# A change to a kernel

A Trainium2 kernel in raw Bass. Each change is traced through the code before it is run; then its result is given, and at the end why.

## The inputs

From the reference program:

~~~python
D_MODEL = 1024
BATCH = 1
SEQ = 256
DEPTH = 2
N_EVEN = (DEPTH + 1) // 2
N_ODD = DEPTH // 2
DN_ALPHA = (2.0 * DEPTH) ** 0.25
DN_BETA = (8.0 * DEPTH) ** -0.25
LN_EPS = 1e-5
NEG = -1e30
Q_BLOCK = 128
GM_WIDTH = D_MODEL // 2
GM_GROUPS = 4
GM_GROUP_DIM = GM_WIDTH // GM_GROUPS
GM_CHUNK = 128
MLA_HEADS = 8
MLA_NOPE = 64
MLA_ROPE = 32
MLA_V = 64
MLA_Q_RANK = D_MODEL // 4
MLA_KV_RANK = D_MODEL // 8
ROPE_BASE = 10000.0
AB_IN = 2 * GM_WIDTH + MLA_Q_RANK + MLA_KV_RANK + MLA_ROPE
AB_MIX = GM_WIDTH + MLA_HEADS * MLA_V
AB_SPLITS = (GM_WIDTH, 2 * GM_WIDTH, 2 * GM_WIDTH + MLA_Q_RANK,
             2 * GM_WIDTH + MLA_Q_RANK + MLA_KV_RANK)
NSA_HEADS = 16
NSA_GROUPS = 2
NSA_HPG = NSA_HEADS // NSA_GROUPS
NSA_DH = 64
NSA_CMP_LEN = 32
NSA_CMP_STRIDE = 16
NSA_CMP_HIDDEN = 256
NSA_SEL_LEN = 64
NSA_TOPK = 8
NSA_SEL_QBLOCK = 64
NSA_WINDOW = 512
NSA_BRANCHES = 3
NSA_KV = NSA_GROUPS * NSA_DH
C_MIX = NSA_HEADS * NSA_DH
NSA_FORCE = 1e4
MOE_GROUPS = 4
TOP_K = 2
def setup_inputs(seed=0):
    out = dict(first_inputs(seed))
    for name, value in second_inputs(seed + 1).items():
        if name != "x":
            out[name + "_2"] = value
    return out
def setup_inputs(seed=0):
    import zlib
    import numpy as np
    out = dict(_drawn_inputs(seed))
    spreads = {}
    factors = {'ab_gm_ln_b': 3.218,
     'ab_mla_q_norm': 4.335,
     'c_gate_b': 2.726,
     'mlstm_b_i_2': 45.608,
     'mlstm_norm_w_2': 3.019,
     'norm_xattn_w_2': 8.0,
     'norm_mem_w_2': 3.113,
     'norm_final_w_2': 8.411}
    for name, (base, spread) in spreads.items():
        noise = np.random.default_rng([zlib.crc32(name.encode()), seed]).standard_normal(out[name].shape)
        drawn = base * np.exp(spread * noise) if base else spread * noise
        out[name] = __import__('jax').numpy.asarray(drawn.astype(out[name].dtype))
    for name, factor in factors.items():
        out[name] = (out[name] * factor).astype(out[name].dtype)
    return out
~~~

## The kernel

This version passes the check below. Parts that the changes do not touch are left out, as marked.

~~~python
import math
from contextlib import ExitStack
import numpy as np
import concourse.bass as bass
from concourse import mybir
F32 = mybir.dt.float32
F32R = mybir.dt.float32r
I32 = mybir.dt.int32
U32 = mybir.dt.uint32
ALU = mybir.AluOpType
ACT = mybir.ActivationFunctionType
AX_X = mybir.AxisListType.X
P = 128
TOK = 256
TT = TOK // P
D = 1024
KD = D // P
# ... lines 18 to 24 left out
RMS_EPS = 1e-6
class Signal:
    def __init__(self, sem):
        self.sem, self.count, self.base = sem, 0, 0
    def up(self, n=1):
        self.count += n
        return self.sem, n
    def at(self, n):
        assert n > 0
        return self.sem, self.base + n
    def now(self):
        return self.sem, self.count
class WeightRing:
# ... lines 38 to 54 left out
    def next(self, src, split=False):
# ... lines 56 to 63 left out
    def take(self, pe, src):
        tile = self.next(src)
        pe.wait_ge(*tile.landed)
        return tile.whole
class Tile:
# ... lines 69 to 74 left out
    def round_high(self, act):
# ... lines 76 to 78 left out
        self.ring.nc.scalar.activation(self.high, self.whole, ACT.Copy).then_inc(self.ring.high_ready, 1)
    def leave_low(self, dve):
        dve.wait_ge(self.ring.high_ready, self.s + 1)
        self.ring.nc.vector.tensor_tensor(self.low, self.whole, self.high.bitcast(F32), ALU.subtract).then_inc(self.ring.split_ready, 1)
# ... lines 83 to 91 left out
    return nc.tensor.matmul(out, ll, rh, start=False, stop=stop)
def k_tiles(w):
    return w.rearrange("(k p) n -> p k n", p=P)
class Core:
    def __init__(self, nc, ctx):
        self.nc, self.ctx = nc, ctx
        self.signals = {}
        self.order = []
        self.ended = 0
        self.own_products = 0
        self.names = {}
    def sb(self, name, shape, dt=F32, ctx=None):
        times = self.names[name] = self.names.get(name, 0) + 1
        return (ctx or self.ctx).enter_context(
            self.nc.sbuf_tensor(name if times == 1 else f"{name}_{times}", shape, dt))
    def sb_twice(self, name, shape, ctx=None):
# ... lines 108 to 112 left out
    def new_sem(self, name):
        return self.ctx.enter_context(self.nc.semaphore(name))
    def sig(self, name):
        if name not in self.signals:
            self.signals[name] = Signal(self.new_sem(name))
        return self.signals[name]
    def link(self, eng, ins):
# ... lines 120 to 122 left out
        eng.wait_ge(*s.now())
    def dve(self, ins):
        self.link(self.nc.vector, ins)
    def act(self, ins):
# ... lines 127 to 133 stand in the diff
        @self.block.tensor
        def _(pe):
            pe.drain().then_inc(*s.up())
# ... lines 137 to 152 stand in the diff
    nc = c.nc
    c.ident = c.sb("ident", [P, P])
    c.tri01 = c.sb("tri01", [P, P])
    c.ones = c.sb("ones", [P, P])
    c.S, c.S_rounded = c.sb_twice("scores", [P, 2, 8, TOK])
    c.PT, c.PT_rounded = c.sb_twice("probs_turned", [P, 2, 512])
    c.diag = c.PT[:, :, :].rearrange("p j (t n) -> p j t n", n=P)[:, :, 0:TT]
    c.scaled = c.S[:, :, :, :].rearrange("p a b t -> p (a b t)")[:, 0:TT * D].rearrange("p (t d) -> p t d", d=D)
    c.neg_max, c.row_sum = c.sb("neg_max", [P, 2, 8]), c.sb("row_sum", [P, 2, 8])
    c.recip = c.sb("recip", [P, 8])
    c.stats, c.rstd = c.sb("norm_stats", [P, 4, 8, 2]), c.sb("norm_rstd", [P, 4, 8, 1])
    c.var, c.newton = c.sb("norm_var", [P, 4, 8, 1]), c.sb("norm_newton", [P, 8, 1])
    c.bn = c.sb("norm_parts", [P, 8, 2, 6])
    c.gain, c.bias = c.sb("gain", [P, D]), c.sb("bias", [P, D])
    c.mask = c.sb("mask", [P, TOK])
    c.x = c.sb("x", [P, TT, D])
    c.xT, xl = c.sb_twice("xT", [P, KD, TOK])
    c.spare_x, c.xh = c.sb_twice("xT_high", [P, KD, TOK])
    c.xl = xl
    c.xs = (c.xh[:, :, :], xl[:, :, :])
    c.psum = c.ctx.enter_context(nc.psum_tensor("psum", [P, 8, 512], F32))
# ... lines 174 to 188 left out
    def _(act):
        act.dma_start(c.x[:, :, :], c.arg["x"][0].rearrange("(t p) d -> p t d", p=P)).then_inc(*x_landed.up(16))
        act.wait_ge(*x_landed.now())
# ... lines 192 to 195 left out
    def _(pool):
        for dst, src in items:
            pool.dma_start(dst, src, allow_slow_non_contiguous=True).then_inc(*landed.up(16))
def load_params(c, items):
    landed = c.sig("params_landed")
    @c.block.scalar
    def _(act):
        for dst, src in items:
            act.dma_start(dst, src, allow_slow_non_contiguous=True).then_inc(*landed.up(16))
        act.wait_ge(*landed.now())
def bcast(v, n=P):
    return v.partition_broadcast(n)
def transpose_stage(c, groups, join=True, before=None):
    nc = c.nc
    turned, copied = c.sig("blocks_turned"), {"act": c.sig("turned_copied_act"), "dve": c.sig("turned_copied_dve"),
                                              "both": c.sig("turned_split")}
    high = c.sig("turned_high")
    @c.block.tensor
    def _(pe):
        for g, (ins, dst, who) in enumerate(groups):
# ... lines 216 to 222 left out
            last.then_inc(*turned.up())
    def copies(eng, name, copy):
        for g, (ins, dst, who) in enumerate(groups):
# ... lines 226 to 233 left out
            eng.wait_ge(*turned.at(g + 1))
            copy(dst, src).then_inc(*copied[name].up())
    @c.block.scalar
    def _(act):
        copies(act, "act", lambda d, s: nc.scalar.activation(d, s, ACT.Copy))
    @c.block.vector
    def _(dve):
        copies(dve, "dve", nc.vector.tensor_copy)
    if join:
        c.join()
def split_copy(c, name, eng, dst, src, ready, high, done):
    hi, lo = dst
    if name == "act":
        eng.wait_ge(*ready)
        c.nc.scalar.activation(hi, src, ACT.Copy).then_inc(*high.up())
    else:
        done_now = done.up()
        eng.wait_ge(high.sem, high.base + done.count - done.base)
        c.nc.vector.tensor_tensor(lo, src, hi.bitcast(F32), ALU.subtract).then_inc(*done_now)
def rows_to_columns(c, src, dst, n, join=True):
# ... lines 254 to 263 left out
def norm_stage(c, items, join=True, done=None):
    nc = c.nc
    stats = c.stats
# ... lines 267 to 269 left out
        for j, it in enumerate(items):
# ... lines 271 to 281 left out
                    nc.vector.tensor_tensor_reduce(it["dst"][:, i, :], s, s, 1.0 / w, 0.0, ALU.mult,
                                                   ALU.add, m[:, i, 1:2])
            dve.drain()
            nc.vector.tensor_scalar(c.var[:, j, 0:n, :], m[:, 0:n, 1:2], it["eps"], None, ALU.add).then_inc(*have_stats.up())
    @c.block.scalar
    def _(act):
        for j, it in enumerate(items):
            n = it["src"].shape[1]
            act.wait_ge(*have_stats.at(j + 1))
            nc.scalar.activation(c.rstd[:, j, 0:n, :], c.var[:, j, 0:n, :], ACT.Sqrt).then_inc(*have_rstd.up())
    @c.block.vector
    def _(dve):
        for j, it in enumerate(items):
            if it["kind"] == "ln":
                for i in range(it["src"].shape[1]):
                    nc.vector.scalar_tensor_tensor(it["dst"][:, i, :], it["src"][:, i, :], stats[:, j, i, 0:1],
                                                   it["gain"], ALU.subtract, ALU.mult)
        for j, it in enumerate(items):
# ... lines 300 to 305 left out
                    last = nc.vector.scalar_tensor_tensor(dst, dst, r, it["bias"], ALU.mult, ALU.add)
# ... lines 307 to 309 left out
                    last = nc.vector.scalar_tensor_tensor(dst, src, r, it["gain"], ALU.mult, ALU.mult)
# ... lines 311 to 315 left out
def inverse_root(c, r, v, h):
    nc = c.nc
    nc.vector.drain()
    c.dve(nc.vector.reciprocal(r, r))
    c.dve(nc.vector.tensor_tensor(h, r, r, ALU.mult))
    c.dve(nc.vector.tensor_tensor(h, h, v, ALU.mult))
    c.dve(nc.vector.tensor_scalar(h, h, -0.5, 1.5, ALU.mult, ALU.add))
    c.dve(nc.vector.tensor_tensor(r, r, h, ALU.mult))
def rms_scales(c, j, src, gain, y, landed):
    nc = c.nc
    summed, rooted, ready = c.sig(f"squares_summed_{j}"), c.sig(f"rms_root_{j}"), c.sig(f"rms_diagonal_{j}")
    ss, var, r = c.stats[:, j, 0:TT, 0:1], c.var[:, j, 0:TT, :], c.rstd[:, j, 0:TT, :]
    @c.block.scalar
    def _(act):
        if landed is not None:
            act.wait_ge(*landed)
        for t in range(TT):
            junk = c.psum[:, 4 * j + 2 * t:4 * j + 2 * t + 2, :].rearrange("p a b -> p (a b)")
            nc.scalar.activation(junk, src[:, t, :], ACT.Square, accum_out=c.stats[:, j, t, 0:1])
        act.drain().then_inc(*summed.up())
    @c.block.vector
    def _(dve):
        if landed is not None:
            dve.wait_ge(*landed)
        for t in range(TT):
            nc.vector.tensor_tensor(y[:, t, :], src[:, t, :], gain, ALU.mult)
        dve.wait_ge(*summed.now())
        nc.vector.tensor_scalar(var, ss, 1.0 / D, RMS_EPS, ALU.mult, ALU.add).then_inc(*rooted.up())
    @c.block.scalar
    def _(act):
        act.wait_ge(*rooted.now())
        nc.scalar.activation(r, var, ACT.Sqrt).then_inc(*rooted.up())
    @c.block.vector
    def _(dve):
        dve.wait_ge(*rooted.now())
        inverse_root(c, r, var, c.newton[:, 0:TT, :])
        for t in range(TT):
            nc.vector.tensor_scalar(c.diag[:, j, t, :], c.ident[:, :], c.rstd[:, j, t, :], None, ALU.mult)
        dve.drain().then_inc(*ready.up())
def rms_columns(c, parts, join=True):
    nc = c.nc
    turned, high, done = c.sig("rms_turned"), c.sig("rms_high"), c.sig("rms_split")
# ... lines 358 to 360 left out
    def _(pe):
        for g, (j, y, dst, k0, t) in enumerate(groups):
            pe.wait_ge(*c.sig(f"rms_diagonal_{j}").now())
            for i in range(4):
                last = nc.tensor.matmul(c.psum[:, bank(g), i * P:(i + 1) * P], y[:, t, (k0 + i) * P:(k0 + i + 1) * P],
                                        c.diag[:, j, t, :], start=True, stop=True)
            last.then_inc(*turned.up())
    def copies(eng, which, copy):
        for g, (j, y, dst, k0, t) in enumerate(groups):
            at = lambda d: d[:, k0:k0 + 4, t * P:(t + 1) * P]
            result = c.psum[:, bank(g), :].rearrange("p (k t) -> p k t", k=4)
            if isinstance(dst, tuple):
                split_copy(c, ("act", "dve")[which], eng, tuple(at(d) for d in dst), result, turned.at(g + 1), high, done)
            elif g % 2 == which:
                eng.wait_ge(*turned.at(g + 1))
                copy(at(dst), result)
    @c.block.scalar
    def _(act):
        copies(act, 0, lambda d, s: nc.scalar.activation(d, s, ACT.Copy))
    @c.block.vector
    def _(dve):
        copies(dve, 1, nc.vector.tensor_copy)
# ... lines 383 to 386 left out
        self.xT, self.w, self.n0, self.width, self.who, self.take = xT, w, n0, width, who, take
# ... lines 388 to 392 left out
        src = k_tiles(self.w)[:, :, self.n0:self.n0 + self.width]
# ... lines 394 to 396 left out
        self.ready = (c.ring.used, self.tiles[-1].n + 1)
# ... lines 398 to 432 left out
class Own:
    def __init__(self, fill, who, take):
        self.fill, self.who, self.take, self.tiles = fill, who, take, []
    def claim(self, c):
        c.own_products += 1
        self.ready = (c.sig("own_products").sem, c.own_products)
# ... lines 439 to 444 left out
        self.who, self.run = who, run
def split(eng, name, tiles):
    for tile in tiles:
        if tile.s is not None and name not in tile.split_by:
# ... lines 449 to 457 left out
    def _(act):
        split(act, "act", tiles)
    @c.block.vector
    def _(dve):
        split(dve, "dve", tiles)
def projection(c, jobs, join=True, then=None):
    taken = {"act": c.sig("results_taken_act"), "dve": c.sig("results_taken_dve")}
    order, jobs = jobs, [x for x in jobs if not isinstance(x, Step)]
# ... lines 466 to 468 left out
    def _(pe):
        for j, job in enumerate(jobs):
            if j >= 4:
                w0 = jobs[j - 4].who
                pe.wait_ge(*taken[w0].at(sum(x.who == w0 for x in jobs[:j - 3])))
            job.multiply(c, pe, j % 4)
    def takes(eng, name):
        for job in order:
# ... lines 477 to 483 left out
            if job.who == name:
                eng.wait_ge(*job.ready)
                job.take(job.out(c, j % 4)).then_inc(*taken[name].up())
    @c.block.scalar
    def _(act):
        takes(act, "act")
    @c.block.vector
    def _(dve):
        takes(dve, "dve")
    if join:
# ... lines 494 to 504 stand in the diff
    probs, turned, copied = c.sig("probs_ready"), c.sig("probs_turned"), c.sig("turned_probs_copied")
    pv_group, written = c.sig("pv_group_done"), c.sig("outputs_written")
    kts = [t + 1 if causal else TT for t, _ in batches]
    quads = n // 4
    units = [(j, h) for j in range(len(batches)) for h in range(quads)]
    groups, of_unit = [], []
    for u, (j, h) in enumerate(units):
# ... lines 512 to 519 left out
    def _(pe):
        def scores(u):
            (j, h), nk = units[u], kts[units[u][0]] * P
            t, b = batches[j]
            if u >= 2:
                pe.wait_ge(*scaled.at(u - 1))
# ... lines 526 to 529 left out
        def turn(g):
# ... lines 531 to 537 left out
            last.then_inc(*turned.up())
# ... lines 539 to 563 left out
    def _(act):
        def exps(u, part):
            j, h = units[u]
            nk, parts = kts[j] * P, len(of_unit[u])
# ... lines 568 to 578 left out
        for u in range(len(units)):
            mine = of_unit[u]
            more = len(of_unit[u + 1]) if gated is None and u + 1 < len(units) else 0
            for x, g in enumerate(mine):
                act.wait_ge(*turned.at(g + 1))
                if g >= PTS:
                    act.wait_ge(*pv_group.at(g - PTS + 1))
                nc.scalar.activation(PT[g % PTS], c.psum[:, 4 + g % 2, :], ACT.Copy).then_inc(*copied.up())
# ... lines 587 to 591 left out
    def _(dve):
        def finish(u):
# ... lines 594 to 606 left out
            o = c.psum[:, 6 + u % 2, 0:4 * dv]
            dst = out(t, b)[:, 4 * h:4 * h + 4, :]
            if paired:
                rr = rr.rearrange("p (a b) -> p b a", a=2).unsqueeze(3).broadcast_to([P, 2, 2, dv])
                o = o.rearrange("p (b a d) -> p b a d", a=2, d=dv)
                dst = dst.rearrange("p (b a) d -> p b a d", a=2)
            else:
                rr = rr.unsqueeze(2).broadcast_to([P, 4, dv])
                o = o.rearrange("p (b d) -> p b d", d=dv)
# ... lines 616 to 622 stand in the diff
                dve.wait_ge(*turned.at(last_group[u - 4]))
            sc = c.psum[:, 2 * (u % 2):2 * (u % 2) + 2, :].rearrange("p a (b k) -> p (a b) k", b=2)[:, :, 0:nk]
            dst = S[:, u % 4, :, 0:nk]
            if gated is not None and nk == TOK:
                for i in range(4):
                    last = nc.vector.tensor_tensor_reduce(dst[:, i, :], sc[:, i, :], gated[0](t, nk)[:, i, :], scale, 0.0,
                                                          ALU.mult, ALU.add, row_sum[:, u % 4, i:i + 1])
                dve.drain().then_inc(*scaled.up())
                dve.wait_ge(*scaled.now())
                dve.drain().then_inc(*probs.up(len(of_unit[u])))
            elif gated is not None:
                nc.vector.scalar_tensor_tensor(dst, sc, scale, gated[0](t, nk), ALU.mult, ALU.mult).then_inc(*scaled.up())
                dve.wait_ge(*scaled.now())
                nc.vector.tensor_reduce(row_sum[:, u % 4, :], dst, AX_X, ALU.add).then_inc(*probs.up(len(of_unit[u])))
            elif signs[u] < 0:
                for i in range(4):
                    nc.vector.tensor_tensor_reduce(dst[:, i, :], sc[:, i, :], bias(t, h, nk)[:, i, :], -scale, 3e38,
                                                   ALU.add, ALU.min, neg_max[:, u % 4, i:i + 1])
                dve.drain().then_inc(*scaled.up())
                maxed.up()
                dve.drain().then_inc(maxed.sem, 1)
            else:
                if bias is None:
                    nc.vector.tensor_scalar(dst, sc, scale, None, ALU.mult).then_inc(*scaled.up())
                else:
# ... lines 648 to 659 stand in the diff
MLA_H, MLA_NOPE, MLA_ROPE, MLA_V = 8, 64, 32, 64
MLA_QK = MLA_NOPE + MLA_ROPE
MLA_QR, MLA_KVR = 256, 128
ROPE_BASE = 10000.0
def causal_bias(c):
    def bias(t, h, nk):
        m = c.mask[:, TOK - nk:TOK]
        return m.unsqueeze(1).broadcast_to([P, 4, nk])
# ... lines 668 to 673 left out
def post_norm(c, columns=True):
# ... lines 675 to 677 left out
    def _(dve):
        dve.wait_ge(*landed)
    norm_stage(c, [dict(src=c.x[:, :, :], dst=c.x[:, :, :], kind="ln", eps=LN_EPS, gain=c.gain[:, :],
                        bias=c.bias[:, :])], join=False, done=done)
# ... lines 682 to 697 left out
def ab_mixer(c, cat, ctx, ahead):
    nc, arg = c.nc, c.arg
    sb = lambda name, shape, dt=F32: c.sb("ab_" + name, shape, dt, ctx)
    half = MLA_ROPE // 2
    u, v = sb("u", [P, TT, GM_W]), sb("v", [P, TT, GM_W])
    low = sb("low", [P, TT, MLA_QR + MLA_KVR + MLA_ROPE])
# ... lines 704 to 738 left out
    def _(dve):
# ... lines 740 to 742 left out
        dve.wait_ge(*c.sig("mixer_params_landed").now())
# ... lines 744 to 760 left out
    def _(act):
        act.wait_ge(*angles.at(1))
        nc.scalar.activation(trig[:, :, :, :], ang[:, :, :, :], ACT.Sin)
    ws_turned, ws_masked = c.sig("spatial_turned"), c.sig("spatial_masked")
    @c.block.tensor
    def _(pe):
        ws = c.ring.take(pe, arg["ab_gm_ws"][0].rearrange("g t s -> t g s"))
        for g in range(GM_G):
            last = nc.tensor.transpose(c.psum[:, 0, g * P:(g + 1) * P], ws[:, g, :], c.ident[:, :])
        last.then_inc(c.ring.used, 1)
        c.ws_tile = c.ring.tiles
    @c.block.vector
    def _(dve):
        dve.wait_ge(c.ring.used, c.ws_tile)
        nc.vector.tensor_tensor(wsT[:, :, :], c.psum[:, 0, :].rearrange("p (g t) -> p g t", g=GM_G),
                                c.tri01[:, :].unsqueeze(1).broadcast_to([P, GM_G, P]), ALU.mult)
    norm_stage(c, [
        dict(src=v[:, :, :], dst=v[:, :, :], kind="ln", eps=LN_EPS, gain=gm_g[:, :], bias=gm_b[:, :]),
        dict(src=low[:, :, 0:MLA_QR], dst=lown[:, :, 0:MLA_QR], kind="rms", eps=LN_EPS, gain=low_g[:, 0:MLA_QR], bias=None),
        dict(src=low[:, :, MLA_QR:MLA_QR + MLA_KVR], dst=lown[:, :, MLA_QR:], kind="rms", eps=LN_EPS,
             gain=low_g[:, MLA_QR:], bias=None)])
    rows_to_columns(c, lown, lowT, 3)
    mixed = c.sig("spatial_mixed")
    @c.block.tensor
    def _(pe):
        for t in range(TT):
            for g in range(GM_G):
                last = nc.tensor.matmul(c.psum[:, t, g * P:(g + 1) * P], wsT[:, g, :], v[:, t, g * P:(g + 1) * P],
                                        start=True, stop=True)
            last.then_inc(*mixed.up())
    @c.block.vector
    def _(dve):
        for t in range(TT):
            dve.wait_ge(*mixed.at(t + 1))
            for g in range(GM_G):
                s = slice(g * P, (g + 1) * P)
                nc.vector.scalar_tensor_tensor(cat[:, t, s], c.psum[:, t, s], bs[:, g:g + 1], u[:, t, s],
                                               ALU.add, ALU.mult)
# ... lines 799 to 827 left out
    attention(c, [(t, 0) for t in range(TT)], MLA_H, MLA_V, ahead=ahead(),
              q=lambda t, b, i: qT[0:MLA_QK, i, t * P:(t + 1) * P], k=lambda b, i, nk: kT[0:MLA_QK, i, 0:nk],
              v=lambda b, i, s: vrow[:, s, i * MLA_V:i * MLA_V + P],
              out=lambda t, b: cat[:, t, GM_W:].rearrange("p (h d) -> p h d", h=MLA_H),
              scale=MLA_QK ** -0.5, bias=causal_bias(c), paired=False)
NSA_H, NSA_G, NSA_D = 16, 2, 64
# ... lines 834 to 841 left out
    sb = lambda name, shape, dt=F32: c.sb("c_" + name, shape, dt, ctx)
# ... lines 843 to 879 left out
    at = lambda i: C_MIX + i * NSA_KV
    def spread(i, copy):
        def take(r):
            for g in range(NSA_G):
                for a in range(2):
                    last = copy(kvT[a * 64:(a + 1) * 64, i, g, :], r[g * 64:(g + 1) * 64, 0, :])
            return last
        return take
    parts = (c.xh[:, :, :], input_lows[:, :, :].rearrange("p t (k s) -> p (t k) s", s=TOK))
    high = c.sig("input_high")
# ... lines 890 to 950 left out
    def _(act):
        act.wait_ge(c.ring.used, c.cmp_tile)
        for i in range(2):
            last = nc.scalar.activation(hid[:, i], c.psum[:, 2 * i:2 * i + 2, 0:NSA_G * NCMP], ACT.Gelu_apprx_tanh)
        act.drain().then_inc(*squashed.up())
        act.wait_ge(*built.at(3))
        nc.scalar.activation(gates[:, :, :], gates[:, :, :], ACT.Sigmoid)
    @c.block.vector
    def _(dve):
        dve.wait_ge(*compressed.at(3))
        nc.vector.tensor_copy(kc[0:64, :], c.psum[0:64, 4, 0:NSA_G * NCMP])
        nc.vector.tensor_copy(kc[64:128, :], c.psum[64:128, 5, 0:NSA_G * NCMP])
        for g in range(NSA_G):
            nc.vector.tensor_copy(vc[:, g, :], c.psum[0:NCMP, 6 + g, 0:NSA_D])
# ... lines 965 to 996 left out
    def _(act):
        act.wait_ge(*in_exp.at(1))
        nc.scalar.activation(sc[:, :, :, :], sc[:, :, :, :], ACT.Exp).then_inc(*exped.up())
    turned, copied, out_ready, taken = c.sig("cmp_turned"), c.sig("cmp_copied"), c.sig("cmp_out"), c.sig("cmp_taken")
# ... lines 1001 to 1035 left out
        at = (branch + 1) * 16 + g * 8 + 4 * h
# ... lines 1037 to 1039 left out
        at = slice(g * 512 + h * 256, g * 512 + (h + 1) * 256)
# ... lines 1041 to 1043 left out
    attention(c, [(t, (branch, g)) for g in range(NSA_G) for branch in range(2) for t in (1, 0)], NSA_HPG, NSA_D,
              q=lambda t, b, i: qT[(i % 2) * 64:(i % 2) * 64 + 64, b[1] * 4 + i // 2, t * P:(t + 1) * P],
              k=lambda b, i, nk: kvT[(i % 2) * 64:(i % 2) * 64 + 64, branches[b[0]][0], b[1], 0:nk],
              v=lambda b, i, s: branches[b[0]][1][:, s, b[1] * NSA_D:b[1] * NSA_D + P],
              out=lambda t, b: branches[b[0]][2][:, t, b[1] * 512:(b[1] + 1) * 512].rearrange("p (h d) -> p h d", h=8),
              scale=NSA_D ** -0.5, bias=causal_bias(c), ahead=ahead(), weight=gate, then=add)
# ... lines 1050 to 1099 left out
        high, low = ring.high(s0 + tile - p0, 2, D), ring.low(tile, 2, D)
# ... lines 1101 to 1198 left out
    ready = c.sig("router_logits")
# ... lines 1200 to 1209 left out
    def _(dve):
        dve.wait_ge(*c.sig("router_params_landed").now())
        dve.wait_ge(*ready.at(1))
        if again is not None:
            m = again.shape[2]
            nc.vector.tensor_tensor(again, c.psum[:, 0:TT, 0:m], br[:, 0:m].unsqueeze(1).broadcast_to([P, TT, m]), ALU.add)
        c.dve(nc.vector.tensor_tensor(logits, c.psum[:, 0:TT, 0:n], br.unsqueeze(1).broadcast_to([P, TT, n]), ALU.add))
# ... lines 1217 to 1227 left out
        self.xh, self.xl = parts[:, 0], parts[:, 1]
# ... lines 1229 to 1231 left out
        self.window_low, self.turned = c.sig("window_low_ready"), c.sig("hidden_turned")
# ... lines 1233 to 1247 left out
    def up(self, j):
        return self.gate(j) + 1
# ... lines 1250 to 1257 left out
        psum = c.psum
# ... lines 1259 to 1272 left out
        def third(j, between=None):
# ... lines 1274 to 1311 left out
        before = q - HIGHS if q >= HIGHS else q - HIGHS + 3 * self.chunks - self.per
# ... lines 1313 to 1321 left out
        last = self.chunks - 1
# ... lines 1323 to 1384 left out
        psum = c.psum
# ... lines 1386 to 1436 left out
        made = c.psum[:, 4:8, :].rearrange("p b (m t) -> p (b m) t", m=2)
# ... lines 1438 to 1451 left out
    def half(self, signal, h, i):
        first = 2 * self.chunks * i + self.base[signal] + 1
        return signal.sem, h + first
SLOTS = 2 * TOK
# ... lines 1456 to 1474 left out
        self.gate_made, self.rows_taken, self.turned = c.sig("small_gate_made"), c.sig("small_rows_taken"), c.sig("small_turned")
# ... lines 1476 to 1502 left out
        psum, (high, low) = self.c.psum, self.parts(x, a)
# ... lines 1504 to 1518 left out
        nc, psum = self.c.nc, self.c.psum
# ... lines 1520 to 1529 left out
        nc, psum = self.c.nc, self.c.psum
# ... lines 1531 to 1541 left out
        nc, psum = self.c.nc, self.c.psum
# ... lines 1543 to 1553 left out
        nc, psum = self.c.nc, self.c.psum
# ... lines 1555 to 1683 left out
        made = c.psum[:, 4 + 2 * ((n - 1) % 2):6 + 2 * ((n - 1) % 2), :].rearrange("p b (k s) -> p (b k) s", k=4)
# ... lines 1685 to 1695 left out
    high, low = flat(1), flat(2)
    rounded = c.sig("rows_high")
    @c.block.scalar
    def _(act):
        nc.scalar.activation(high, rows, ACT.Copy).then_inc(*rounded.up())
    @c.block.vector
    def _(dve):
        dve.wait_ge(*rounded.now())
        nc.vector.tensor_tensor(low, rows, high.bitcast(F32), ALU.subtract).then_inc(*c.sig("rows_split").up())
    return high, low
def sparse_experts(c, n, chunks, unroll, narrow, rows, oh, pw, gate, up, down, outT, alpha, ctx, params=(), meanwhile=None):
    nc, ring = c.nc, c.ring
    width = SLOTS + TOK
    ahead = chunks == 1
    sb = lambda name, shape, dt=F32: c.sb("e_" + name, shape, dt, ctx)
# ... lines 1711 to 1739 left out
    def _(pool):
        c.pool(nc.gpsimd.iota(iota_i, pattern=[[1, SLOTS]], base=0, channel_multiplier=0))
        nc.gpsimd.tensor_copy(iota, iota_i).then_inc(*iotas.up())
        nc.gpsimd.memset(xg[:, :, SLOTS:], 0.0)
# ... lines 1744 to 1819 left out
    def _(act):
        act.wait_ge(*spread_turned.now())
        nc.scalar.activation(spread[:, 0:2, :].rearrange("p s t -> p (s t)"), c.psum[:, 6, :], ACT.Copy).then_inc(spread_act.sem, 1)
        for k in range(1, KD, 2):
            act.wait_ge(*gathered.at(k + 1))
            nc.scalar.activation(xg[:, k, 0:SLOTS], c.psum[:, k, :], ACT.Copy)
# ... lines 1826 to 1855 left out
        sem, count = full(tile)
# ... lines 1857 to 1876 left out
        def _(pe):
            small.tensor(pe)
        @c.block.scalar
        def _(act):
            small.scalar(act)
        @c.block.vector
        def _(dve):
            small.vector(dve)
# ... lines 1885 to 1887 left out
        def _(pe):
            for e in range(n):
                by_width(pe, 0, e, lambda w: way.tensor(pe, e, lambda: pe.wait_ge(*nth(written, e, 0, 0)), spare) if w == narrow
                         else way.wide_tensor(pe, e, wide_x, spare))
# ... lines 1892 to 1928 left out
    mixed, slots_turned = c.sig("experts_mixed"), c.sig("slots_turned")
# ... lines 1930 to 1959 left out
    def _(act):
        for g in range(2 * (SLOTS // P)):
            s, h = g // 2, g % 2
            act.wait_ge(*slots_turned.at(g + 1))
            nc.scalar.activation(rows_high[:, s, h, :], c.psum[:, 4 + g % 4, :], ACT.Copy, scale=slot_w[:, s:s + 1]).then_inc(*slots_high.up())
# ... lines 1965 to 1986 left out
    def _(pool):
        c.nc.gpsimd.memset(wr[:, :, n:], 0.0).then_inc(*c.sig("router_padded").up())
    return wr, br
def route_hier(c, layer, params, ctx):
# ... lines 1991 to 2006 left out
    def _(pool):
        nc.gpsimd.iota(iota_i[:, :], pattern=[[1, 8]], base=0, channel_multiplier=0).then_inc(*iotas.up())
    @c.block.vector
    def _(dve):
        nc.vector.memset(g8[:, :, :], -3e38)
        dve.wait_ge(*iotas.now())
        nc.vector.tensor_copy(iota[:, :], iota_i[:, :])
        dve.drain()
# ... lines 2015 to 2049 left out
    def _(act):
        act.wait_ge(*c.sig("router_centred").at(1))
        nc.scalar.activation(eg[:, :, :], eg[:, :, :], ACT.Exp)
        nc.scalar.activation(behind[:, :, :], behind[:, :, :], ACT.Exp)
        act.drain().then_inc(*exped.up())
# ... lines 2055 to 2078 left out
ML_H, ML_D, FX_H, FX_D = 4, 64, 8, 64
ML_W, CF_W, FX_W = ML_H * ML_D, D // 4, FX_H * FX_D
ML_K, CF_K = 4, 31
# ... lines 2082 to 2094 left out
def adopt(jobs, claims):
    jobs = [x for x in jobs if isinstance(x, Job)]
    assert [(x.n0, x.width) for x in jobs] == [(x.n0, x.width) for x in claims]
    for job, other in zip(jobs, claims):
        job.tiles, job.kt, job.per, job.ready = other.tiles, other.kt, other.per, other.ready
def hybrid_buffers(c, layer, ctx):
    arg = c.arg
    sb = lambda name, shape, dt=F32: c.sb(f"h{layer}_" + name, shape, dt, ctx)
# ... lines 2103 to 2112 stand in the diff
    vo = sb("vo", [P, TT, 2 * ML_W])
    fq, fk, fv = sb("fq", [P, FX_H // 2, TOK]), sb("fk", [P, FX_H // 2, TOK]), sb("fv", [P, TT, FX_W + FX_D])
    gates, gb = sb("gates", [P, TT, 2 * ML_H + FX_H]), sb("gb", [P, 2 * ML_H + FX_H])
    norm_w, ln_w, ln_b = sb("norm_w", [P, ML_W]), sb("ln_w", [P, CF_W]), sb("ln_b", [P, CF_W])
    NH = ML_H + FX_H
    lf, ab, F, A = (sb(x, [P, TT, NH]) for x in ("lf", "ab", "F", "A"))
    dm = sb("dm", [P, ML_H * 3 * P])
    df = sb("df", [P, FX_H * 3 * P])
# ... lines 2121 to 2132 left out
def hybrid_mixer(c, layer, cat, buffers, claims, ahead):
    nc, arg = c.nc, c.arg
    NT, NH = 2 * ML_W // P, ML_H + FX_H
    qk_in, qk, cf_in, cf, sg, mw, mb, cw, cb, vo, fq, fk, fv, \
        gates, gb, norm_w, ln_w, ln_b, lf, ab, F, A, dm, df, mneg, floor = buffers
    def decay(buf, n, t):
        return buf[:, 0:n * P].rearrange("p (h k) -> p h k", h=n) if t == 0 else \
            buf[:, n * P:].rearrange("p (h k) -> p h k", h=n)
# ... lines 2141 to 2150 left out
    def take_edge(dst, g0, g1):
        def take(r):
            c.dve(nc.vector.tensor_copy(dst, r[:, :, 0:HV]))
            return nc.vector.tensor_copy(gates[:, :, g0:g1], r[:, :, HV:HV + g1 - g0])
        return take
    def gate_bias(dve):
        dve.wait_ge(*c.sig("mixer_params_landed").now())
# ... lines 2158 to 2160 left out
    def gate_logs(act):
        act.wait_ge(*abs_ready.at(1))
        c.act(nc.scalar.activation(ab[:, :, :], ab[:, :, :], ACT.Exp, scale=-1.0))
        nc.scalar.activation(ab[:, :, :], ab[:, :, :], ACT.Ln, bias=c.ones[:, 0:1]).then_inc(*log_ready.up())
    def log_forget(dve):
        dve.wait_ge(*log_ready.at(1))
        nc.vector.scalar_tensor_tensor(lf[:, :, :], zf, 0.0, ab[:, :, :], ALU.min, ALU.subtract).then_inc(*lf_ready.up())
# ... lines 2168 to 2176 left out
    def decay_rows(h0):
# ... lines 2178 to 2186 left out
        def take(r):
            for h in range(h0, h0 + 4):
                n, i, buf = (ML_H, h, dm) if h < ML_H else (FX_H, h - ML_H, df)
                pos = heads_position(i, n, True)
                for t in range(TT):
                    nk = (t + 1) * P
# ... lines 2193 to 2234 left out
    glu = [Step("dve", gate_glu)] + [Step("dve", taps_glu(k, min(k + 4, CF_K))) for k in range(0, CF_K, 4)]
    more = [
# ... lines 2237 to 2243 left out
    jobs = [
# ... lines 2245 to 2247 left out
        Cols(c.xs, w, 0, 256, "act", cp(qk_in[:, 0:2, pad:])),
        Step("act", gate_logs),
        Step("dve", log_forget),
        Cols(c.xs, w, 256, 256, "act", cp(qk_in[:, 2:4, pad:])),
        Own(sum_products, "dve", take_sums),
        Cols(c.xs, w, Z_GLU, 256, "act", cp(cf_in[:, :, cpad:])),
        decay_rows(0), decay_rows(4),
# ... lines 2255 to 2267 stand in the diff
        pool.drain().then_inc(*padded.up())
# ... lines 2269 to 2302 stand in the diff
def cross_attention(c, layer, before, after):
    nc, arg = c.nc, c.arg
    with ExitStack() as ctx:
        sb = lambda name, shape, dt=F32: c.sb(f"x{layer}_" + name, shape, dt, ctx)
# ... lines 2307 to 2309 left out
        o, oT = sb("o", [P, TT, XA_W]), tuple(x[:, 0:XA_H, :] for x in c.xs)
# ... lines 2311 to 2326 left out
        attention(c, [(t, 0) for t in range(TT)], XA_H, XA_D, ahead=claim(c, jobs),
# ... lines 2328 to 2330 left out
                  scale=XA_D ** -0.5, bias=None, paired=False, causal=False)
# ... lines 2332 to 2341 left out
def dense_ffn(c, start):
    with ExitStack() as ctx:
        pre_norm(c, c.bias[:, :])
        c.join()
        claims, then = hybrid_claims(c, 1)
        stream_ffn(c, FFC, start, then, ctx)
    return claims
def flat_moe(c, layer):
    nc, arg = c.nc, c.arg
    with ExitStack() as ctx:
# ... lines 2352 to 2364 left out
        def _(dve):
            for t in range(TT):
                nc.vector.tensor_scalar(rows[:, t, :], c.scaled[:, t, :], c.rstd[:, 0, t, :], None, ALU.mult)
        @c.block.gpsimd
        def _(pool):
            nc.gpsimd.memset(zero[:, :], 0.0)
            nc.gpsimd.memset(wr[:, :, EXP2:], 0.0).then_inc(*c.sig("router_padded").up())
            nc.gpsimd.iota(iota_i[:, :], pattern=[[1, 8]], base=0, channel_multiplier=0)
        c.join()
        @c.block.vector
        def _(dve):
            nc.vector.tensor_copy(iota[:, :], iota_i[:, :])
            dve.drain()
# ... lines 2378 to 2393 left out
        def weigh(dve):
            nc.vector.tensor_tensor(e1[:, :, :], top[:, :, 1:2], top[:, :, 0:1], ALU.subtract).then_inc(*centred.up())
# ... lines 2396 to 2401 left out
        def _(act):
            act.wait_ge(*c.sig("router_centred").at(1))
            nc.scalar.activation(e1[:, :, :], e1[:, :, :], ACT.Exp).then_inc(*exped.up())
# ... lines 2405 to 2470 left out
def build(nc, arg, out):
    with ExitStack() as ctx:
# ... lines 2473 to 2478 left out
        def stages():
            for layer, mixer in enumerate((ab_mixer, nsa_mixer)):
                with ExitStack() as m:
                    cat = c.sb(f"cat{layer}", [P, TT, D], ctx=m)
# ... lines 2483 to 2499 left out
            for layer in range(DEPTH):
                with ExitStack() as m:
                    cat = c.sb(f"cat{2 + layer}", [P, TT, D], ctx=m)
                    gain = c.gain[:, :]
                    if layer == 0:
                        gain = cat[:, 0, :]
                        load_ahead(c, "gain_landed", [(gain, bcast(arg["norm_mix_w_2"][0]))])
                        post_norm(c, columns=False)
                    hybrid_params = hybrid_buffers(c, layer, m)
# ... lines 2509 to 2515 stand in the diff
                    dense.append(start)
                    return tiles
                cross_attention(c, layer, jobs, claim_dense if layer == 0 else None)
                if layer == 0:
# ... lines 2520 to 2525 left out
        stored, scaled = c.sig("result_stored"), c.sig("result_scaled")
        out_rows = out[0].rearrange("(t p) d -> p t d", p=P)
        @c.block.vector
        def _(dve):
            nc.vector.tensor_scalar(res[:, 0, :], res[:, 0, :], c.rstd[:, 0, 0, :], None, ALU.mult).then_inc(*scaled.up())
        @c.block.scalar
        def _(act):
            act.wait_ge(*c.sig("rms_diagonal_0").now())
            c.act(nc.scalar.activation(res[:, 1, :], res[:, 1, :], ACT.Copy, scale=c.rstd[:, 0, 1, :]))
            act.dma_start(out_rows[:, 1, :], res[:, 1, :]).then_inc(*stored.up(16))
            act.wait_ge(*scaled.at(1))
            act.dma_start(out_rows[:, 0, :], res[:, 0, :]).then_inc(*stored.up(16))
            act.wait_ge(*stored.now())
# ... lines 2539 to 2556 left out
~~~

## The check

Each version is built for the chip and then run in the instruction-level simulator with its race detector on. The run must end, and the outputs must be finite and agree with the reference within bounds. A version can fail by a data race, a semaphore race, a deadlock, NaN or inf, wrong values, a read of memory that it has not written, or a refusal by the build. The simulator fills memory that was never written with NaN and refuses most reads of bytes that still belong to an earlier tile.

## Change 1, to the kernel above

~~~diff
--- before.py
+++ after.py
@@ -127,7 +127,7 @@
         self.link(self.nc.scalar, ins)
     def pool(self, ins):
         self.link(self.nc.gpsimd, ins)
-    def join(self):
+    def join(self, pool=True):
         s = self.sig("stage_ended")
         self.ended += 1
         total = 4 * self.ended
@@ -137,16 +137,17 @@
             pe.wait_ge(s.sem, total)
         @self.block.scalar
         def _(act):
-            act.drain().then_inc(*s.up())
+            act.drain().then_inc(*s.up(1 if pool else 2))
             act.wait_ge(s.sem, total)
         @self.block.vector
         def _(dve):
             dve.drain().then_inc(*s.up())
             dve.wait_ge(s.sem, total)
-        @self.block.gpsimd
-        def _(pool):
-            pool.drain().then_inc(*s.up())
-            pool.wait_ge(s.sem, total)
+        if pool:
+            @self.block.gpsimd
+            def _(pool):
+                pool.drain().then_inc(*s.up())
+                pool.wait_ge(s.sem, total)
         for x in self.signals.values():
             x.base = x.count
 def constants(c):
@@ -494,11 +495,12 @@
         c.join()
 def heads_position(i, n, paired):
     return i // 4 * 4 + 2 * (i % 2) + i % 4 // 2 if paired else i
-def attention(c, batches, n, dv, q, k, v, out, scale, bias, paired=True, causal=True, gated=None, join=True, ahead=(), weight=None, then=None):
+def attention(c, batches, n, dv, q, k, v, out, scale, bias, paired=True, causal=True, gated=None, join=True, ahead=(), weight=None, then=None, between={}, third=None):
     nc = c.nc
     with ExitStack() as ctx:
-        third = c.sb("probs_third", [P, 512], ctx=ctx)
-    PT = [c.PT[:, 0, :], c.PT[:, 1, :], third[:, :]]
+        if third is None:
+            third = c.sb("probs_third", [P, 512], ctx=ctx)[:, :]
+    PT = [c.PT[:, 0, :], c.PT[:, 1, :], third]
     S = c.S[:, :, :, :].rearrange("p a (h b) t -> p (a h) b t", h=2)
     neg_max, row_sum = (x[:, :, :].rearrange("p a (h b) -> p (a h) b", h=2) for x in (c.neg_max, c.row_sum))
     scored, scaled, maxed = c.sig("scores_ready"), c.sig("scores_scaled"), c.sig("maxima_ready")
@@ -616,7 +618,8 @@
             nc.vector.tensor_tensor(dst, o, rr, ALU.mult).then_inc(*written.up())
             if then is not None:
                 then(dve, t, b, h, written)
-        for u, (j, h) in enumerate(units):
+        def prepare(u):
+            (j, h) = units[u]
             (t, b), nk = batches[j], kts[j] * P
             dve.wait_ge(*scored.at(u + 1))
             if u >= 4:
@@ -648,12 +651,15 @@
                     nc.vector.scalar_tensor_tensor(dst, sc, scale, bias(t, h, nk), ALU.mult, ALU.add).then_inc(*scaled.up())
                 dve.wait_ge(*scaled.now())
                 nc.vector.tensor_reduce(neg_max[:, u % 4, :], dst, AX_X, ALU.max, negate=True).then_inc(*maxed.up())
-            if u == len(units) - 1:
+        for x in range(len(units) + 3):
+            if x < len(units):
+                prepare(x)
+            if x == len(units) - 1:
                 split(dve, "dve", ahead)
-            if u >= 3:
-                finish(u - 3)
-        for u in range(max(0, len(units) - 3), len(units)):
-            finish(u)
+            if x >= 3:
+                finish(x - 3)
+            if x in between:
+                between[x](dve)
     if join:
         c.join()
 GM_W, GM_G = 512, 4
@@ -2103,10 +2109,11 @@
     NT = 2 * ML_W // P
     flat, at = c.S[:, :, :, :].rearrange("p a b t -> p (a b t)"), 0
     views = []
-    for n, width in ((NT, ML_K - 1 + TOK), (2, CF_K - 1 + TOK), (2, TOK)):
+    for n, width in ((NT, ML_K - 1 + TOK), (2, TOK)):
         views.append(flat[:, at:at + n * width].rearrange("p (n t) -> p n t", n=n))
         at += n * width
-    qk_in, cf_in, sg = views
+    qk_in, sg = views
+    cf_in = sb("cf_in", [P, 2, CF_K - 1 + TOK])
     qk, cf = sb("qk", [P, NT, TOK]), sb("cf", [P, 2, TOK])
     mw, mb = sb("mw", [P, NT, ML_K]), sb("mb", [P, NT])
     cw, cb = sb("cw", [P, 2, CF_K]), sb("cb", [P, 2])
@@ -2255,13 +2262,14 @@
         Cols(c.xs, w, Z_GLU + 256, 256, "act", lambda r: nc.scalar.activation(sg[:, :, :], r, ACT.Sigmoid)),
         decay_rows(8),
         Step("dve", decay_maxima), more[0], Step("dve", convolve_qk)] + (
-        glu[:2] + more[1:2] + glu[2:4] + more[2:3] + glu[4:5] + more[3:4] + glu[5:7] + more[4:6] + glu[7:8] + more[6:] + glu[8:])
+        glu[:2] + more[1:2] + glu[2:3] + more[2:3] + glu[3:4] + more[3:4] + glu[4:5] + more[4:])
     adopt(jobs, claims)
-    c.join()
+    c.join(pool=False)
     load_ahead(c, "gain_landed", [(c.bias[:, :], bcast(arg["norm_xattn_w_2"][layer])),
                                   (c.gain[:, :], bcast(arg["norm_mem_w_2"][layer]))])
     @c.block.gpsimd
     def _(pool):
+        pool.wait_ge(*c.sig("rms_turned").now())
         nc.gpsimd.memset(qk_in[:, :, 0:pad], 0.0)
         nc.gpsimd.memset(cf_in[:, :, 0:cpad], 0.0)
         nc.gpsimd.memset(fv[:, :, FX_W:], 0.0)
@@ -2269,34 +2277,99 @@
     projection(c, jobs, join=False)
     c.join()
     half = lambda i: slice((i % 2) * 64, (i % 2) * 64 + 64)
-    hm = vo[:, :, 0:ML_W]
-    attention(c, [(t, 0) for t in range(TT)], ML_H, ML_D,
+    third = c.xT[:, 0:2, :].rearrange("p k t -> p (k t)")
+    attention(c, [(t, 0) for t in range(TT)], FX_H, FX_D,
+              q=lambda t, b, i: fq[half(i), i // 2, t * P:(t + 1) * P], k=lambda b, i, nk: fk[half(i), i // 2, 0:nk],
+              v=lambda b, i, s: fv[:, s, i * FX_D:i * FX_D + P],
+              out=lambda t, b: cat[:, t, ML_W + CF_W:].rearrange("p (h d) -> p h d", h=FX_H),
+              scale=1.0, bias=lambda t, h, nk: decay(df, FX_H, t)[:, 4 * h:4 * h + 4],
+              between={2: glu[5].run, 3: glu[6].run}, third=third)
+    og = vo[:, :, ML_W:]
+    @c.block.scalar
+    def _(act):
+        nc.scalar.activation(og, og, ACT.Sigmoid)
+    attention(c, [(t, 0) for t in range(TT)], ML_H, ML_D, ahead=ahead(),
               q=lambda t, b, i: qk[half(i), i // 2, t * P:(t + 1) * P], k=lambda b, i, nk: qk[half(i), 2 + i // 2, 0:nk],
               v=lambda b, i, s: vo[:, s, i * ML_D:i * ML_D + P],
               out=lambda t, b: cat[:, t, 0:ML_W].rearrange("p (h d) -> p h d", h=ML_H),
-              scale=ML_D ** -0.5, bias=None,
+              scale=ML_D ** -0.5, bias=None, between={2: glu[7].run, 3: glu[8].run}, third=third,
               gated=(lambda t, nk: decay(dm, ML_H, t), lambda t: floor[:, t, :]))
-    attention(c, [(t, 0) for t in range(TT)], FX_H, FX_D, ahead=ahead(),
-              q=lambda t, b, i: fq[half(i), i // 2, t * P:(t + 1) * P], k=lambda b, i, nk: fk[half(i), i // 2, 0:nk],
-              v=lambda b, i, s: fv[:, s, i * FX_D:i * FX_D + P],
-              out=lambda t, b: cat[:, t, ML_W + CF_W:].rearrange("p (h d) -> p h d", h=FX_H),
-              scale=1.0, bias=lambda t, h, nk: decay(df, FX_H, t)[:, 4 * h:4 * h + 4])
-    transpose_stage(c, [([cf[:, i, t * P:(t + 1) * P] for i in range(2)], cat[:, t, ML_W:ML_W + CF_W], "dve") for t in range(TT)])
-    og = vo[:, :, ML_W:]
-    norm_stage(c, [dict(src=cat[:, t, 0:ML_W].rearrange("p (h d) -> p h d", h=ML_H),
-                        dst=hm[:, t, :].rearrange("p (h d) -> p h d", h=ML_H), kind="rms", eps=RMS_EPS, gain=None, bias=None)
-                   for t in range(TT)] +
-               [dict(src=cat[:, :, ML_W:ML_W + CF_W], dst=cat[:, :, ML_W:ML_W + CF_W], kind="ln", eps=RMS_EPS,
-                     gain=ln_w[:, :], bias=ln_b[:, :])])
+    hybrid_tail(c, cat, cf, vo, norm_w, ln_w, ln_b)
+def hybrid_tail(c, cat, cf, vo, norm_w, ln_w, ln_b):
+    nc = c.nc
+    hm, og = vo[:, :, 0:ML_W], vo[:, :, ML_W:]
+    heads = lambda x: x.rearrange("p t (h d) -> p t h d", d=ML_D)
+    conf = cat[:, :, ML_W:ML_W + CF_W]
+    squares = c.scaled[:, 0, 0:TT * ML_W].rearrange("p (t d) -> p t d", t=TT)
+    NR = TT * ML_H + TT
+    var, rstd, newton = (x.rearrange("p j n a -> p (j n a)")[:, 0:NR] for x in (c.var[:, 0:2], c.rstd[:, 0:2], c.stats[:, 2:4]))
+    turned, squared, summed, rooted = c.sig("conv_turned"), c.sig("heads_squared"), c.sig("variances_ready"), c.sig("variance_roots")
+    normed, made, mixed = c.sig("conv_normed"), c.sig("conv_squashed"), c.sig("heads_mixed")
+    columns, high, low = c.sig("columns_turned"), c.sig("columns_high"), c.sig("columns_low")
+    order = (4, 6, 2, 0)
+    ready = {4: None, 6: None, 2: made, 0: mixed}
+    @c.block.tensor
+    def _(pe):
+        for t in range(TT):
+            for i in range(2):
+                last = nc.tensor.transpose(c.psum[:, t, i * P:(i + 1) * P], cf[:, i, t * P:(t + 1) * P], c.ident[:, :])
+            last.then_inc(*turned.up())
+        for x, k in enumerate(order):
+            if ready[k] is not None:
+                pe.wait_ge(*ready[k].at(1))
+            for j in range(2):
+                for t in range(TT):
+                    last = nc.tensor.transpose(c.psum[:, 4 + x, (2 * j + t) * P:(2 * j + t + 1) * P],
+                                               cat[:, t, (k + j) * P:(k + j + 1) * P], c.ident[:, :])
+            last.then_inc(*columns.up())
+    def result(x):
+        return c.psum[:, 4 + x, :].rearrange("p (k t) -> p k t", k=2)
     @c.block.scalar
     def _(act):
-        nc.scalar.activation(cat[:, :, ML_W:ML_W + CF_W], cat[:, :, ML_W:ML_W + CF_W], ACT.Silu)
-        nc.scalar.activation(og, og, ACT.Sigmoid).then_inc(*c.sig("output_gate").up())
+        def take(x):
+            act.wait_ge(*columns.at(x + 1))
+            nc.scalar.activation(c.xh[:, order[x]:order[x] + 2, :], result(x), ACT.Copy).then_inc(*high.up())
+        nc.scalar.activation(squares, cat[:, :, 0:ML_W], ACT.Square).then_inc(*squared.up())
+        take(0)
+        act.wait_ge(*summed.at(1))
+        nc.scalar.activation(rstd, var, ACT.Sqrt).then_inc(*rooted.up())
+        take(1)
+        act.wait_ge(*normed.at(1))
+        nc.scalar.activation(conf, conf, ACT.Silu).then_inc(*made.up())
+        take(2)
+        take(3)
     @c.block.vector
     def _(dve):
-        c.dve(nc.vector.tensor_tensor(hm, hm, norm_w[:, :].unsqueeze(1).broadcast_to([P, TT, ML_W]), ALU.mult))
-        dve.wait_ge(*c.sig("output_gate").at(1))
-        nc.vector.tensor_tensor(cat[:, :, 0:ML_W], hm, og, ALU.mult)
+        def take(x):
+            dve.wait_ge(*high.at(x + 1))
+            ks = slice(order[x], order[x] + 2)
+            nc.vector.tensor_tensor(c.xl[:, ks, :], result(x), c.xh[:, ks, :].bitcast(F32), ALU.subtract).then_inc(*low.up())
+        for t in range(TT):
+            dve.wait_ge(*turned.at(t + 1))
+            nc.vector.bn_stats(c.bn[:, t, 0, :], c.psum[:, t, 0:CF_W])
+        dve.drain()
+        for t in range(TT):
+            nc.vector.bn_aggr(c.stats[:, 0, t, :], c.bn[:, t, 0, :])
+        dve.wait_ge(*squared.at(1))
+        nc.vector.tensor_reduce(newton[:, 0:TT * ML_H], squares.rearrange("p t (h d) -> p (t h) d", d=ML_D), AX_X, ALU.add)
+        dve.drain()
+        nc.vector.tensor_scalar(var[:, TT * ML_H:], c.stats[:, 0, 0:TT, 1], RMS_EPS, None, ALU.add)
+        nc.vector.tensor_scalar(var[:, 0:TT * ML_H], newton[:, 0:TT * ML_H], 1.0 / ML_D, RMS_EPS, ALU.mult, ALU.add)
+        dve.drain().then_inc(*summed.up())
+        for t in range(TT):
+            nc.vector.scalar_tensor_tensor(conf[:, t, :], c.psum[:, t, 0:CF_W], c.stats[:, 0, t, 0:1], ln_w[:, :], ALU.subtract, ALU.mult)
+        nc.vector.tensor_tensor(hm, cat[:, :, 0:ML_W], norm_w[:, :].unsqueeze(1).broadcast_to([P, TT, ML_W]), ALU.mult)
+        dve.wait_ge(*rooted.at(1))
+        inverse_root(c, rstd, var, newton)
+        for t in range(TT):
+            at = TT * ML_H + t
+            last = nc.vector.scalar_tensor_tensor(conf[:, t, :], conf[:, t, :], rstd[:, at:at + 1], ln_b[:, :], ALU.mult, ALU.add)
+        dve.drain().then_inc(*normed.up())
+        c.dve(nc.vector.tensor_tensor(heads(hm), heads(hm), rstd[:, 0:TT * ML_H].rearrange("p (t h) -> p t h", t=TT).unsqueeze(3).broadcast_to(
+            [P, TT, ML_H, ML_D]), ALU.mult))
+        nc.vector.tensor_tensor(cat[:, :, 0:ML_W], hm, og, ALU.mult).then_inc(*mixed.up())
+        for x in range(4):
+            take(x)
     c.join()
 XA_H, XA_D = 4, 128
 XA_W = XA_H * XA_D
@@ -2509,7 +2582,6 @@
                     pre_norm(c, gain)
                     jobs = residual_jobs(c, c.xs, arg["w_out_2"][layer], 1.0)
                     hybrid_mixer(c, layer, cat, hybrid_params, claims, lambda: claim(c, jobs))
-                    rows_to_columns(c, cat, c.xs, KD)
                 dense = []
                 def claim_dense():
                     start, tiles = claim_dense_ffn(c)
~~~

### Trace

1. The hunks, in order.
- `join(self, pool=True)`: with `pool=False`, ScalarE adds 2 to `stage_ended` and GpSimd neither adds nor waits; `total` stays `4 * self.ended`.
- `attention`: adds `between` and `third`, and replaces its two finishing loops with one loop over `len(units) + 3`.
- `hybrid_buffers`: `cf_in` moves from `c.S` to its own tensor; `sg` slides down inside `c.S`.
- Job list: `glu[5:]` leaves the projection.
- `hybrid_mixer`: uses `c.join(pool=False)`, and GpSimd waits on `rms_turned` before its three memsets.
- The attentions swap order, `third` is a view of `c.xT`, and the output gate moves.
- `hybrid_tail` replaces the transpose, norm and column stages, using PSUM banks 0, 1 and 4 to 7 and writing `c.xh` and `c.xl`.
- `rows_to_columns` after the mixer is removed.

2. Join arithmetic. With no GpSimd block, PE adds 1, ScalarE 2 and VectorE 1, which is 4. If the previous total is 4(N-1), the three engines reach 4N, so no count is missing. Can anything else contribute to that 4N? GpSimd's next printed join is the one after `projection(c, jobs, join=False)`, where it executes `pool.drain().then_inc(*s.up())`. Whether that can come early depends on what holds GpSimd between the two joins.

3. GpSimd's instructions after the shortened join, in order, are the DMAs of `load_ahead(c, "gain_landed", ...)`, `pool.wait_ge(*c.sig("rms_turned").now())`, the memsets, the `padded` drain, and the next join's drain and increment. Its only new wait is on PE's last RMS group. ScalarE and VectorE still have to copy or split that PSUM result before their own join N drains. Once PE's `last.then_inc(*turned.up())` lands, GpSimd can clear, drain and add its increment for join N+1.
With base 4(N-1), PE's 1, ScalarE's 2 and GpSimd's early 1 reach 4N while VectorE is still splitting. So `wait_ge(s.sem, total)` can be met by different increments. That is a semaphore race in the ordering, though the three memsets make it unlikely on a given timing.

4. The DMAs come ahead of that wait. The body of `load_ahead` is `for dst, src in items: pool.dma_start(...)`, with no wait between `def _(pool)` and the loop. The destinations here are `c.bias[:, :]` and `c.gain[:, :]`. Before the change, GpSimd's join wait placed these writes after all VectorE work of the preceding norm. Now nothing printed does so, and the `rms_turned` wait is later in GpSimd's stream, so it cannot hold them back.

5. Who still reads those bytes? In the build loop, `gain = c.gain[:, :]` is the default, and only layer 0 replaces it with `cat[:, 0, :]`. `pre_norm(c, gain)` leads to `rms_scales`, whose VectorE block runs `nc.vector.tensor_tensor(y[:, t, :], src[:, t, :], gain, ALU.mult)` for t = 0 and 1. Layer 1 therefore reads `c.gain` while GpSimd, already past its last full join, may write `norm_mem_w_2` there. Could `pre_norm` contain a join that orders this? Its body is left out, but `dense_ffn` calls `pre_norm(c, c.bias[:, :])` and follows it at once with `c.join()`, and the mixer likewise had its own join right after claiming. That points to no join inside.

6. Layer 0 takes its RMS gain from `cat`, so is it clear? Just before, `post_norm(c, columns=False)` runs `norm_stage` with `gain=c.gain[:, :]`, `bias=c.bias[:, :]` and `join=False`. Its VectorE reads of both tensors come in that norm, those of the bias at its end. The tail of `post_norm` is left out, so whether a join follows cannot be confirmed; `done=done` suggests a signal handed to the next stage. If there is none, the same DMAs race with these reads already in layer 0.

7. Does `gain_landed` protect the buffers? It signals completion of the loads, not consumption of the old contents. It raises a second question: layer 0's gain load uses the same signal. The Trainium skill's DMA page states that with two DMAs sharing one semaphore, early engine increments of the later one can fill the earlier one's count. The consuming wait is left out, so this stays secondary.

8. Attention loop. With FX, eight heads give two quads and two batches, so four units. x = 0 to 2 prepares units 0 to 2, x = 3 prepares unit 3 and finishes unit 0, and x = 4 to 6 finishes 1 to 3. With ML there are two units: x = 0 and 1 prepare, x = 3 and 4 finish. `between` keys 2 and 3 are hit in both. `CF_K` = 31 gives eight tap steps plus the gate, so indices 5 to 8 exist and each runs once. The order closes.

9. Does attention now overwrite convolution input? `S` is written by `prepare`, but `cf_in` is now separate. Its size is 2 × 286 × 4 = 2288 bytes per partition, partly offset by dropping the 2048-byte `third`. `sg` still lies in `c.S`, but its reader `gate_glu` is `glu[0]`, before the projection's join. The removed alias closes this.

10. `third` is `c.xT[:, 0:2, :]`, 512 columns, equal to the old width. `sb_twice` gives `xT` and `xl` on the same bytes; the projection's reads of `c.xs` end at its join, and `hybrid_tail` writes `c.xl` after the attention join. No overlap is found.

11. `hybrid_tail`. `squares` needs 512 of 1024 columns in a row of `c.scaled`, which lies in `c.S`, idle after attention. `NR` = 10 fits the 16-element slices. PE's transposes of columns 4 to 7 need only attention output; column 2 waits for `made`, column 0 for `mixed`. VectorE increments `normed` before ScalarE's Silu and `mixed` before `take(0)`, while ScalarE's `take(0)` needs only PE, so no cycle appears. Banks 0 and 1 are reread by VectorE only after `turned`, and PE's later writes go to banks 4 to 7. The statistics reads sit behind drains and the squared wait.

12. Weighing. The plain fault is the unguarded load into `c.gain` and `c.bias`, issued ahead of the new wait while VectorE reads the old gains; it holds in layer 1 unless an unprinted join intervenes, and probably in layer 0. The mixed counts on `stage_ended` are a second fault that could be reported instead, since they already exist in layer 0. The DMA needs no intermediate work before it writes, so a data race is the likelier first report.

Verdict before the run: it fails with a data race (chance of passing: 8 in 100).

### Result

The version failed with a semaphore race.

~~~text
SemaphoreRace: Pool (I-18448) increments semaphore 114:stage_ended from 116 to 117 and is not ordered after Activation (I-18156)'s wait for it >= 116, which can be met by PE (I-17501) (incremented it to 113), DVE (I-17509) (incremented it to 116) and also by DVE (I-17509) (incremented it to 116) and this update: on hardware the wait may pass after either.
~~~

## Trying a fix

Step 3 found it. The message's 116 is `total` of the shortened join; Pool's step to 117 is its `pool.drain().then_inc(*s.up())` for the next join, unordered against Activation's wait. A repair can put Pool behind all counted increments, and behind the gain readers of steps 4 to 6.

~~~diff
--- before.py
+++ after.py
@@ -148,4 +148,8 @@
             def _(pool):
                 pool.drain().then_inc(*s.up())
+                pool.wait_ge(s.sem, total)
+        else:
+            @self.block.gpsimd
+            def _(pool):
                 pool.wait_ge(s.sem, total)
         for x in self.signals.values():
~~~

With `pool=False` the other engines still do not wait for GpSimd, but GpSimd now passes only after their four counts, so its next increment follows every counted one. The loads into `c.bias` and `c.gain` and the memsets follow the same wait. The total stays 4 and no cycle appears, since the three engines reach this join without GpSimd's later work. A fault in left-out lines, or values in `hybrid_tail`, could still have been hidden. Chance of passing: 84 in 100.

The patched version passed the check.

The run confirms that GpSimd's wait in the `else` branch clears the reported race; no chip ran it. It cures the fault with more order than needed: GpSimd's loads and memsets no longer overlap the engines' work before the join, and `pool.wait_ge(*c.sig("rms_turned").now())` adds nothing. The other engines still do not wait for GpSimd there. That the gain loads raced was not tested alone. Steps 5 and 6 rest on left-out lines.

## Why change 1 failed

For a wait for at least a count, an increment that the wait did not count and that can stand in for one it counted must be ordered after the wait or after the increments that the wait counted. `rms_turned` gives neither: it comes from PE's matmul, before PE's join drain. Before the change, GpSimd's own `pool.wait_ge(s.sem, total)` in `join` gave the second.

A chip is exposed too. The Trainium skill's architecture page says that engines run in parallel and synchronize only through semaphores. With VectorE's 1 replaced by GpSimd's, the join no longer guarantees VectorE's work. Actual damage there was not run.

The trace in hindsight. Step 3 found the fault; step 12 misranked it. Step 3 called it "unlikely on a given timing" and step 12 preferred the DMA because it "needs no intermediate work before it writes". Both judged by time, while the detector asks whether increments are ordered. The semaphore fault follows from `join` and GpSimd's printed stream alone; the data race leaned on the unprinted `pre_norm` and `post_norm`, and step 5 only inferred no join inside. Step 3 worked the case without VectorE; the message names one without PE.

Step 11 is loose: `c.stats[:, 2:4]` has 32 elements, not 16; 10 still fits.

The message does not name the DMA race. In the patched version GpSimd's wait for the join's total precedes `load_ahead`, and VectorE's gain reads precede its join drain, so those reads are ordered before the loads.

To carry over. When an engine is dropped from a barrier that shares a cumulative semaphore with full barriers, check whether its next increment can stand in for a participant's missing one; adding 2 elsewhere fixes the total, not the ordering.
